# A change to a kernel

A Trainium2 kernel in raw Bass. Each change is traced through the code before it is run; then its result is given, and at the end why.

## The inputs

From the reference program:

~~~python
D_MODEL = 1024
BATCH = 1
SEQ = 256
DEPTH = 1
HEAD_DIM = 64
NSA_HEADS = 8
NSA_KV_GROUPS = 2
NSA_HPG = NSA_HEADS // NSA_KV_GROUPS
NSA_WIDTH = NSA_HEADS * HEAD_DIM
NSA_KV_COLS = NSA_KV_GROUPS * HEAD_DIM
FOX_HEADS = 8
FOX_WIDTH = FOX_HEADS * HEAD_DIM
CMP_BLOCK = 32
CMP_STRIDE = 16
CMP_HIDDEN = 256
SEL_BLOCK = 64
SEL_TOPN = 16
SEL_Q_BLOCK = 32
WINDOW = 512
Q_BLOCK = 128
N_EXPERTS = 32
TOP_K = 4
D_FF = D_MODEL
SWIGLU_LIMIT = 7.0
SWIGLU_ALPHA = 1.702
RMS_EPS = 1e-6
NEG_INF = -1e30
FORCED_SCORE = 1e9
S1 = NSA_WIDTH
S2 = S1 + 6 * NSA_KV_COLS
S3 = S2 + 3 * NSA_HEADS
S4 = S3 + 3 * FOX_WIDTH
S5 = S4 + FOX_HEADS
D_IN = S5 + 2 * D_MODEL
kernel_name = 'hybrid_nsa_fox_moe_block'
~~~

The reference program's inputs, by name, type and shape:

~~~text
x: float32 [1, 256, 1024]
g_attn: float32 [1, 1024]
w_in: float32 [1, 1024, 4896]
qn_nsa: float32 [1, 64]
kn_cmp: float32 [1, 64]
kn_sel: float32 [1, 64]
kn_win: float32 [1, 64]
pos_cmp_k: float32 [1, 32, 64]
w_ck1: float32 [1, 2048, 256]
b_ck1: float32 [1, 256]
w_ck2: float32 [1, 256, 64]
b_ck2: float32 [1, 64]
pos_cmp_v: float32 [1, 32, 64]
w_cv1: float32 [1, 2048, 256]
b_cv1: float32 [1, 256]
w_cv2: float32 [1, 256, 64]
b_cv2: float32 [1, 64]
b_nsa_gate: float32 [1, 24]
qn_fox: float32 [1, 64]
kn_fox: float32 [1, 64]
b_forget: float32 [1, 8]
w_up_nsa: float32 [1, 512, 1024]
w_up_fox: float32 [1, 512, 1024]
b_merge: float32 [1, 2048]
w_out: float32 [1, 1024, 1024]
g_mlp: float32 [1, 1024]
w_router: float32 [1, 1024, 32]
b_router: float32 [1, 32]
w_e_gate: float32 [1, 32, 1024, 1024]
b_e_gate: float32 [1, 32, 1024]
w_e_up: float32 [1, 32, 1024, 1024]
b_e_up: float32 [1, 32, 1024]
w_e_down: float32 [1, 32, 1024, 1024]
b_e_down: float32 [1, 32, 1024]
~~~

## The kernel

This version passes the check below. Parts that the changes do not touch are left out, as marked.

~~~python
from contextlib import ExitStack
import concourse.bass as bass
from concourse import mybir
ALU = mybir.AluOpType
ACT = mybir.ActivationFunctionType
F32 = mybir.dt.float32
F32R = mybir.dt.float32r
I32 = mybir.dt.int32
AX = mybir.AxisListType
P = 128
T = 256
NT = T // P
# ... lines 13 to 16 left out
HN = 8
G = 2
HF = 8
NC = 16
CMP_BLOCK, CMP_STRIDE = 32, 16
E = 32
C = 64
ROUNDS = T // C
# ... lines 25 to 28 left out
LIMIT, SWISH = 7.0, 1.702
RING = (3, 4, 5)
EX_ORDER = (7, 3, 6, 4, 5, 0, 1, 2)
EX_SLOTS = len(EX_ORDER)
IN_HEADS = EX_SLOTS
STEPS = 4
# ... lines 35 to 41 left out
def build(nc, a, out):
    with ExitStack() as ctx:
        def sb(name, shape, dt=F32):
            return ctx.enter_context(nc.sbuf_tensor(name, shape, dt))
        def sem(name):
            return ctx.enter_context(nc.semaphore(name))
        banks = [ctx.enter_context(nc.psum_tensor(f"bank{i}", [P, 512], F32)) for i in range(4)]
        bank45 = ctx.enter_context(nc.psum_tensor("bank45", [P, 2, 512], F32))
        bank67 = ctx.enter_context(nc.psum_tensor("bank67", [P, 2, 512], F32))
        PJ = [banks[0], banks[1]]
# ... lines 52 to 57 stand in the diff
        ring = sb("ring", [P, EX_SLOTS, 4096])
        spare = sb("spare", [P, 2, 4096])
        x = sb("x", [P, NT, D])
        with ExitStack() as parts:
            oT_hi = parts.enter_context(nc.sbuf_tensor("oT_hi", [P, 4, 2, T], F32R))
        xn = sb("xn", [P, NT, D])
        rows = ring[:, 7, :]
        with ExitStack() as parts:
            oT_lo = parts.enter_context(nc.sbuf_tensor("oT_lo", [P, 4, 2, T], F32R))
        with ExitStack() as parts:
            parts.enter_context(nc.sbuf_tensor("expert_rows", [P, 1536], F32))
# ... lines 69 to 80 left out
        ident = sb("ident", [P, P])
        causal = sb("causal", [P, T])
        upto = sb("upto", [P, P])
        before = upto
# ... lines 85 to 94 left out
        total_i = sb("total_i", [1, 3], I32)
# ... lines 96 to 128 left out
        e_g, e_sig, e_u, e_h, e_y = (hb(2560 + 512 * i) for i in range(5))
        e_hT = hb(5120).rearrange("p (k h s) -> p k h s", h=2, s=C)
# ... lines 131 to 146 left out
        gate = sm_(48, "p (t n) -> p t n", t=NT)
# ... lines 148 to 176 left out
        hotT = work[:, 896:1152].rearrange("p (t q) -> p t q", t=NT)
        combT = work[0:E, 1152:1408].rearrange("p (t q) -> p t q", t=NT)
        logits = work[:, 1472:1536].rearrange("p (t e) -> p t e", t=NT)
        x_in = [sem(f"x_in{t}") for t in range(NT)]
        vec_in, small_in, ebias_in, bdown_in, out_sent = map(sem, (
            "vec_in", "small_in", "ebias_in", "bdown_in", "out_sent"))
        gain_rows_in, kv_lead_in, w_c2_in, w_r_in = map(sem, ("gain_rows_in", "kv_lead_in", "w_c2_in", "w_r_in"))
        gain_turned, gain_kept = sem("gain_turned"), sem("gain_kept")
        ring_in = [sem(f"ring_in{i}") for i in range(EX_SLOTS)] + [sem("in_heads")]
        spare_in = [sem(f"spare_in{i}") for i in range(2)]
        vrow_set, pool_step, consts_made = map(sem, ("vrow_set", "pool_step", "consts_made"))
        mean_made, inv_made = sem("mean_made"), sem("inv_made")
        order_made = sem("order_made")
        v_step, a_step, v_loop_step = sem("vector_step"), sem("scalar_step"), sem("vector_loop_step")
        vec_turned, vec_kept = sem("vec_turned"), sem("vec_kept")
        xn_made, xn_turned, hT_made = sem("xn_made"), sem("xn_turned"), sem("hT_made")
        hT_hi_made, hT_lo_made = sem("hT_hi_made"), sem("hT_lo_made")
        hi_made, chunk_used = sem("hi_made"), sem("chunk_used")
        lo_made, lo_made_v = sem("low_made_by_gpsimd"), sem("low_made_by_vector")
        proj_done, proj_read_a, proj_read_v = sem("proj_done"), sem("proj_read_a"), sem("proj_read_v")
        gates_kept, gates_tanh, f_abs, f_exp, f_ln, f_neg = map(sem, (
            "gates_kept", "gates_tanh", "f_abs", "f_exp", "f_ln", "f_neg"))
        f_summed, f_placed = sem("f_summed"), sem("f_placed")
        kv_turned, blk_made, hid_done, hid_in, hid_tanh, hid_made, hid_rows, hid_turned = map(sem, (
            "kv_turned", "blk_made", "hid_done", "hid_in", "hid_tanh", "hid_made", "hid_rows", "hid_turned"))
        ck_done, ck_kept, ck_turned, ck_ready = map(sem, ("ck_done", "ck_kept", "ck_turned", "ck_ready"))
        turned, kept_a, kept_v = sem("turned"), sem("kept_a"), sem("kept_v")
        cs_done, cs_max, cs_exp, cp_made, cp_turned, cpT_made = map(sem, (
            "cs_done", "cs_max", "cs_exp", "cp_made", "cp_turned", "cpT_made"))
        s_done, s_max, p_made, p_scaled, p_turned, pT_made, o_done = map(sem, (
            "s_done", "s_max", "p_made", "p_scaled", "p_turned", "pT_made", "o_done"))
        merge_done, merge_made = sem("merge_done"), sem("merge_made")
        oT_hi_made, oT_lo_made, up_done, y_made, yT_hi_made, yT_lo_made, out_used, out_done = map(sem, (
            "oT_hi_made", "oT_lo_made", "up_done", "y_made", "yT_hi_made", "yT_lo_made", "out_used",
            "out_done"))
        squared, xn_ready, summed, lg_moved, lg_exp, comb_made = map(sem, ("squared", "xn_ready", "summed", "lg_moved", "lg_exp", "comb_made"))
        lg_done, sel_made, pos_done, route_made, comb_turned, combT_made = map(sem, (
            "lg_done", "sel_made", "pos_done", "route_made", "comb_turned", "combT_made"))
        hot_made, gathered, ex_made = sem("hot_made"), sem("gathered"), sem("ex_made")
        bias_hi_made, bias_made, sel_ready, gain_in = map(sem, ("bias_hi_made", "bias_made", "sel_ready", "gain_in"))
        last_half, load_counted = sem("last_out_half"), sem("load_counted")
        hotw_made, hotw_turned, hotT_made = sem("hotw_made"), sem("hotw_turned"), sem("hotT_made")
        half_done = {m: sem(f"expert_{m}_half_done") for m in ("gate", "up", "down")}
        mat_done = {m: sem(f"expert_{m}_done") for m in ("gate", "up", "down")}
        g_made, sig_made, up_read, eh_made, eh_turned, ehT_made = map(sem, (
# ... lines 222 to 227 stand in the diff
            + [([k[:, t] for t in range(NT)], kT, gain_of(row)) for k, kT, row in ((ks_tok, ksT, R_KS), (kw_tok, kwT, R_KW))]
        N_WIDE = len(WIDE)
        UNITS = [(fk_tok, fkT, 2 * i, gain_of(R_KF)) for i in range(4)] \
            + [(fq_tok, fqT, 2 * i, scaled[:, 20:21]) for i in range(4)]
        N_UNITS = N_WIDE + len(UNITS)
# ... lines 233 to 260 left out
        view, arrives, n_in = {}, {}, [0] * (EX_SLOTS + 1)
        for name, pieces, k, n in BLOCKS:
            s = slot_of[name]
            place = heads if s == IN_HEADS else ring[:, s, :]
# ... lines 265 to 311 left out
        def wait_block(eng, name):
            s, v = arrives[name]
            eng.wait_ge(ring_in[s], v)
        BODY = [("gate", 0, 0), ("down", 0, 1), ("down", 1, 1), ("gate", 1, 0), ("up", 0, 0), ("up", 1, 0)]
        HEAD = [("gate", 0), ("gate", 1), ("up", 0), ("up", 1)]
        def ex_place(m, h, u, first=False):
            if first:
# ... lines 319 to 324 stand in the diff
            return ap.unsqueeze(2).to_broadcast([ap.shape[0], ap.shape[1], n])
        @block.sync
        def _(sp):
            for t in range(NT):
                sp.dma_start(x[:, t, :], a["x"][0, P * t:P * t + P, :]).then_inc(x_in[t], 16)
            def load(name, pieces):
                for u, (src, c0, w) in enumerate(pieces):
                    part = slice(DH * u, DH * u + DH) if name == "up_nsa" else slice(0, P)
                    sp.dma_start(view[name][part, :, c0:c0 + w], src).then_inc(ring_in[slot_of[name]], 16)
# ... lines 334 to 336 left out
            sp.dma_start(view["kv"][:, 4:8, :], w_in[:, 4:8, C_KV:C_KV + 512]).then_inc(ring_in[slot_of["kv"]], 16)
# ... lines 338 to 356 left out
            def source(m, h, e):
                src = a[ex_src[m]][0, bass.ds(e, 1)] if not isinstance(e, int) else a[ex_src[m]][0, e:e + 1]
                return src.rearrange("o (h p k) n -> h p (o k n)", h=2, p=P)[h]
            def load_half(m, h, e, place):
                s = EX_ORDER[place % EX_SLOTS]
# ... lines 362 to 368 stand in the diff
                    for user in ex_freed[ex_place(m, h, 0, True)]:
                        sp.wait_ge(*user)
                    load_half(m, h, 0, ex_place(m, h, 0, True))
            def expert_body(base, u, last=False):
                it = base + u
                if isinstance(it, int):
                    e, e_before, now, prev = it, it - 1, it, it - 1
                else:
                    e = sp.snap(sp.to_reg(it & (E - 1)), min_val=0, max_val=E - 1)
                    e_before = sp.snap(sp.to_reg((it - 1) & (E - 1)), min_val=0, max_val=E - 1)
                    now, prev = sp.to_reg(it), sp.to_reg(it - 1)
                freed_by = [(half_done["up"], prev), (mat_done["up"], prev), (half_done["gate"], now),
                            (half_done["down"], prev), (mat_done["down"], prev), (mat_done["gate"], now)]
                for i, (m, h, back) in enumerate(BODY):
                    if last and m == "gate":
                        continue
                    place = ex_place(m, h, u - back)
                    first = isinstance(it, int) and it == 1
                    if first and place < EX_SLOTS:
                        for user in ex_freed[place]:
                            sp.wait_ge(*user)
                    elif first and (m, h) == ("up", 0):
                        sp.wait_ge(half_done["gate"], 1)
                    else:
                        sp.wait_ge(*freed_by[i])
                    load_half(m, h, e_before if back else e, place)
# ... lines 395 to 413 left out
            for u in range(1, STEPS):
                expert_body(0, u)
            with sp.Fori(STEPS, E - STEPS, STEPS) as base:
                for u in range(STEPS):
                    expert_body(base, u)
            sp.wait_ge(route_made, 1)
            total = sp.value_load(total_i[0:1, 0:1], min_val=E, max_val=ROUNDS * E)
            last_step = sp.value_load(total_i[0:1, 1:2], min_val=E - 1, max_val=ROUNDS * E - 1)
            more = sp.value_load(total_i[0:1, 2:3], min_val=0, max_val=ROUNDS * E - E)
            last_base = sp.snap(sp.to_reg(more + (E - STEPS)), min_val=E - STEPS, max_val=ROUNDS * E - STEPS)
            with sp.If(total > E):
                with sp.Fori(E - STEPS, last_base, STEPS) as base:
# ... lines 426 to 443 stand in the diff
            def step(ins):
                n[0] += 1
                ins.then_inc(pool_step, 1)
                pool.wait_ge(pool_step, n[0])
            nc.gpsimd.memset(vrow, 1.0).then_inc(vrow_set, 1)
            step(nc.gpsimd.memset(minus_half, -0.5))
            step(nc.gpsimd.memset(ident[:, :], 0.0))
            nc.gpsimd.affine_select(out=ident[:, :], in_=ident[:, :], compare_op=ALU.not_equal, fill=1.0,
                                    base=0, pattern=[[-1, P]], channel_multiplier=1).then_inc(consts_made, 1)
            step(nc.gpsimd.memset(ones[:, :], 1.0))
            nc.gpsimd.affine_select(out=upto[:, :], in_=ones[:, :], compare_op=ALU.is_ge, fill=0.0,
                                    base=0, pattern=[[1, P]], channel_multiplier=-1)
            step(nc.gpsimd.iota(causal[:, :], pattern=[[1, T]], base=0, channel_multiplier=0,
                                allow_small_or_imprecise_dtypes=True))
            nc.gpsimd.affine_select(out=causal[:, :], in_=causal[:, :], compare_op=ALU.is_ge, fill=NEG,
                                    base=P, pattern=[[-1, T]], channel_multiplier=1)
# ... lines 460 to 468 left out
            step(nc.gpsimd.affine_select(out=cmask[:, :, :], in_=cmask[:, :, :], compare_op=ALU.is_ge, fill=0.0,
                                         base=1 - CMP_BLOCK, pattern=[[P, NT], [-CMP_STRIDE, NC]], channel_multiplier=1))
            step(nc.gpsimd.iota(cneg[:, :, :], pattern=[[0, NT], [CMP_STRIDE, NC]], base=CMP_BLOCK - 1, channel_multiplier=0,
                                allow_small_or_imprecise_dtypes=True))
            nc.gpsimd.affine_select(out=cneg[:, :, :], in_=cneg[:, :, :], compare_op=ALU.is_ge, fill=NEG,
                                    base=1 - CMP_BLOCK, pattern=[[P, NT], [-CMP_STRIDE, NC]], channel_multiplier=1)
# ... lines 475 to 488 left out
            step(nc.gpsimd.affine_select(out=own_head[:, :], in_=own_head[:, :], compare_op=ALU.is_ge, fill=0.0,
                                         base=0, pattern=[[-NC, HN]], channel_multiplier=1))
            nc.gpsimd.affine_select(out=own_head[:, :], in_=own_head[:, :], compare_op=ALU.is_ge, fill=0.0,
                                    base=NC - 1, pattern=[[NC, HN]], channel_multiplier=-1)
# ... lines 493 to 509 left out
        def _(act):
            n = [0]
            def step(ins):
                n[0] += 1
                ins.then_inc(a_step, 1)
                act.wait_ge(a_step, n[0])
# ... lines 516 to 527 left out
            def keep_high_tile(t, j):
                act.wait_ge(hT_made, 2 * t + j + 1)
                k, q = slice(4 * j, 4 * j + 4), slice(P * t, P * t + P)
                nc.scalar.activation(hT_hi[:, k, q], hT[:, k, q], ACT.Copy).then_inc(hT_hi_made, 1)
            def keep_high_lead(k):
                act.wait_ge(kv_lead_in, 16)
                nc.scalar.activation(w_hi[:, k, :], view["kv"][:, k, :], ACT.Copy).then_inc(hi_made, 1)
# ... lines 535 to 548 left out
            for i in range(12):
# ... lines 550 to 569 left out
                elif b == 1:
                    nc.scalar.activation(vw[:, t], ps[:, 128:256].rearrange("p (g d) -> p g d", g=G), ACT.Copy)
                    nc.scalar.activation(gates[:, t], ps[:, 256:288], ACT.Copy).then_inc(gates_kept, 1)
                    nc.scalar.activation(sq[i % 2][:, 0:P], ps[:, 0:128], ACT.Square).then_inc(proj_read_a, 1)
                    if t == 1:
                        act.wait_ge(gates_kept, 2)
                        nc.scalar.activation(gate[:, :, :], gates[:, :, 0:24], ACT.Tanh, scale=0.5).then_inc(gates_tanh, 1)
# ... lines 577 to 581 left out
                elif b == 5:
                    nc.scalar.activation(fv[:, t], ps[:, :].rearrange("p (h d) -> p h d", h=HF), ACT.Copy).then_inc(proj_read_a, 1)
# ... lines 584 to 588 left out
            def keep_unit_a(n):
                act.wait_ge(turned, n + 1)
                if n < N_WIDE:
                    _, dst, gain = WIDE[n]
                    ins = nc.scalar.activation(dst, TB[0][:, 0:T], ACT.Copy, scale=gain)
                else:
                    _, dst, h0, gain = UNITS[n - N_WIDE]
# ... lines 596 to 615 left out
            def keep_high_o(mix):
                act.wait_ge(o_done, mix + 1)
                for j in range(2):
                    nc.scalar.activation(oT_hi[:, OT_PLACE[2 * mix + j]], OB[j].rearrange("p (k t) -> p k t", k=2),
                                         ACT.Copy).then_inc(oT_hi_made, 1)
# ... lines 621 to 634 left out
            for c in range(KD):
# ... lines 636 to 639 left out
                nc.scalar.activation(yT_hi[:, c, :], yT[:, c, :], ACT.Copy).then_inc(yT_hi_made, 1)
            for kk in range(3, KD):
# ... lines 642 to 646 left out
                if kk == 5:
                    act.wait_ge(ebias_in, 16 * 8)
                    nc.scalar.activation(bias_hi, e_bias[:, :, :], ACT.Copy).then_inc(bias_hi_made, 1)
# ... lines 650 to 660 left out
            def keep_hot(done):
                act.wait_ge(hotw_turned, done)
                nc.scalar.activation(hotT, bank45[:, 1, 0:T].rearrange("p (t q) -> p t q", t=NT), ACT.Copy).then_inc(hotT_made, 1)
            def keep_y(done):
                act.wait_ge(mat_done["down"], done)
                nc.scalar.activation(e_y, banks[3][:, :], ACT.Copy).then_inc(y_kept, 1)
            def expert(it, first):
                if not first:
                    keep_hot(it)
                    keep_y(it)
                act.wait_ge(g_made, it + 1)
                nc.scalar.activation(e_sig, e_g, ACT.Sigmoid, scale=SWISH).then_inc(sig_made, 1)
            expert(0, True)
            act.wait_ge(route_made, 1)
            total = act.value_load(total_i[0:1, 0:1], min_val=E, max_val=ROUNDS * E)
            for u in range(1, STEPS):
                expert(u, False)
            with act.Fori(STEPS, total, STEPS) as base:
# ... lines 679 to 685 stand in the diff
            def step(ins):
                n[0] += 1
                ins.then_inc(v_step, 1)
                dve.wait_ge(v_step, n[0])
            n_inv = [0]
            def inv_rms(dst, src, width):
                nc.vector.tensor_scalar(dst, src, 1.0 / width, EPS, ALU.mult, ALU.add).then_inc(mean_made, 1)
# ... lines 693 to 697 left out
            def keep_hT_tile(gain_col, bank_list, base, t):
                for j in range(2):
                    dve.wait_ge(xn_turned, base + 2 * t + j + 1)
# ... lines 701 to 707 left out
            nc.vector.tensor_copy(vcol[:, R_GA:R_GA + KD], TB[0][:, 0:KD]).then_inc(gain_kept, 1)
# ... lines 709 to 728 left out
            def head_mean(i, n_heads):
# ... lines 730 to 732 left out
                nc.vector.tensor_scalar(rrq[:, 0:n_heads], ssq[:, 0:n_heads], 1.0 / DH, EPS, ALU.mult, ALU.add).then_inc(mean_made, 1)
# ... lines 734 to 750 left out
            def make_blocks(v):
                dve.wait_ge(kv_turned, v + 1)
                tb = TB[v].rearrange("p (g t) -> p g t", g=G)
                for par in range(2):
                    lo = 64 * par
                    for half in range(2):
# ... lines 757 to 760 left out
                        dst = blk[v][lo:lo + 64, 8 * half:8 * half + 8, :, 0:NC - 1].rearrange("p m g i -> p g i m")
# ... lines 762 to 810 left out
            nc.vector.scalar_tensor_tensor(out=hflat, in0=hid_b, scalar=1.0, in1=hid_a, op0=ALU.add, op1=ALU.mult).then_inc(hid_made, 1)
            head_scale(7, 0, HF, fk_tok[:, 1, :, 0:DH])
            dve.wait_ge(f_summed, 1)
            nc.vector.tensor_tensor(before[:, :], upto[:, :], ident[:, :], ALU.subtract).then_inc(order_made, 1)
            nc.vector.tensor_copy(b_router, OB[0][:, 32:64])
            nc.vector.tensor_copy(fk_tok[:, :, :, DH], OB[0][:, 0:16].rearrange("p (t h) -> p t h", t=NT)).then_inc(f_placed, 1)
# ... lines 817 to 824 left out
            nc.vector.tensor_scalar(ck_r[0:NC, :], ck_ss[0:NC, :], 1.0 / DH, EPS, ALU.mult, ALU.add).then_inc(mean_made, 1)
# ... lines 826 to 841 left out
            def keep_unit(n):
                dve.wait_ge(turned, n + 1)
                if n < N_WIDE:
                    _, dst, gain = WIDE[n]
                    ins = nc.vector.tensor_scalar(dst, TB[1][:, 0:T], gain, None, ALU.mult)
                else:
                    _, dst, h0, gain = UNITS[n - N_WIDE]
# ... lines 849 to 882 left out
            def row_max(i, u):
# ... lines 884 to 890 left out
                nc.vector.tensor_tensor_reduce(sm[u][:, P:384], S[u][:, P:384], mask[:, :], scale, -NEG * 2,
                                               ALU.add, ALU.min, nmx[:, u, 1:2]).then_inc(s_max, 1)
            def keep_pT(m):
                dve.wait_ge(p_turned, m + 1)
                nc.vector.tensor_copy(prT[m % 2], TB[m % 2][:, 0:384]).then_inc(pT_made, 1)
# ... lines 896 to 933 left out
            for c in range(KD):
# ... lines 935 to 940 left out
                nc.vector.tensor_tensor(yT[:, c, :], yT[:, c, :], tmp_up, ALU.add).then_inc(y_made, 1)
# ... lines 942 to 956 left out
            for m in range(2):
                nc.vector.scalar_tensor_tensor(out=bias_parts[:, m, :], in0=bias_hi[:, m, :], scalar=less_hi[:, 0:1],
                                               in1=e_bias[:, m, :], op0=ALU.mult, op1=ALU.add).then_inc(bias_made, 1)
# ... lines 960 to 964 left out
            def mean_of(t):
                nc.vector.tensor_scalar(rr[:, t:t + 1], ss[:, t:t + 1], 1.0 / D, EPS, ALU.mult, ALU.add).then_inc(mean_made, 1)
# ... lines 967 to 999 left out
            nc.vector.tensor_tensor(chosen, above[:, :, :], count, ALU.add).then_inc(sel_made, 1)
# ... lines 1001 to 1010 left out
            for t in range(NT):
                nc.vector.scalar_tensor_tensor(out=hot[:, t, :, :], in0=slot_no[:, :].unsqueeze(1).to_broadcast([P, 2, C]), scalar=1.0,
                                               in1=above[:, t, 0:2].unsqueeze(2).to_broadcast([P, 2, C]),
                                               op0=ALU.add, op1=ALU.is_equal).then_inc(hot_made, 1)
# ... lines 1015 to 1017 left out
            for t in range(NT):
                last = nc.vector.tensor_tensor(rt[:, :, :, t], above[:, t, :].unsqueeze(1).to_broadcast([P, ROUNDS, E]),
                                               col(round_off[:, :], E), ALU.add)
            for t in range(NT):
                last = nc.vector.tensor_copy(rt[:, :, :, 2 + t], comb[:, t, :].unsqueeze(1).to_broadcast([P, ROUNDS, E]))
            step(last)
            dve.wait_ge(load_counted, 1)
            step(nc.vector.tensor_reduce(tot[:, 0:1], S[1][:, 0:E], AX.X, ALU.max))
            step(nc.vector.tensor_scalar(tot[:, 1:2], tot[:, 0:1], float(C), None, ALU.is_gt))
            for r in range(2, ROUNDS):
                step(nc.vector.scalar_tensor_tensor(out=tot[:, 1:2], in0=tot[:, 0:1], scalar=float(C * r), in1=tot[:, 1:2],
                                                    op0=ALU.is_gt, op1=ALU.add))
            step(nc.vector.tensor_scalar(tot[:, 2:3], tot[:, 1:2], float(E), float(E), ALU.mult, ALU.add))
# ... lines 1031 to 1037 stand in the diff
                    ins.then_inc(v_loop_step, 1)
                    dve.wait_ge(v_loop_step, it * CHAIN + k[0])
                rv = route[:, :].rearrange("p (s j) -> p s j", j=4)
                rcols = rv[:, it:it + 4, :] if isinstance(it, int) else rv[:, bass.ds(it, 4), :]
# ... lines 1042 to 1048 stand in the diff
                            j = 4 * (2 + i) + t
                            last = nc.vector.tensor_scalar(hot[:, t, i, :], slot_no[:, :], now[:, j:j + 1], None, ALU.is_equal)
                        last.then_inc(hot_made, 1)
                if not first:
                    dve.wait_ge(hotw_turned, it)
                for t in range(NT):
# ... lines 1055 to 1067 stand in the diff
                chain(nc.vector.scalar_tensor_tensor(out=e_u, in0=e_u, scalar=1.0, in1=e_g, op0=ALU.add, op1=ALU.mult))
                dve.wait_ge(sig_made, it + 1)
                nc.vector.tensor_tensor(e_h.rearrange("q (k p) -> q p k", k=4), e_u.rearrange("q (p k) -> q p k", k=4),
                                        e_sig.rearrange("q (p k) -> q p k", k=4), ALU.mult).then_inc(eh_made, 1)
                assert k[0] == CHAIN
            def keep_hT(done):
                dve.wait_ge(eh_turned, done)
                nc.vector.tensor_copy(e_hT, bank45[:, 0, :].rearrange("p (k h s) -> p k h s", h=2, s=C)).then_inc(ehT_made, 1)
            def next_sel(it, u):
                e1 = (it + 1) & (E - 1)
                sel = sel_cols[:, :, e1:e1 + 1] if isinstance(e1, int) else sel_cols[:, :, bass.ds(e1, 1)]
                dve.wait_ge(half_done["up"], it)
                nc.vector.tensor_copy(e_sel[:, (u + 1) % 2, :].rearrange("p (h s) -> p h s", h=2),
                                      sel.to_broadcast([P, 2, C])).then_inc(sel_ready, 1)
            def keep_x(i, u):
                if u % 2 == 0:
                    dst, c = ex_tail, 4
                else:
                    dst, c = ex_lead[((u + 1) // 2) % 2], 0
                dve.wait_ge(gathered, i + 2)
                nc.vector.tensor_tensor(dst, banks[0][:, :].rearrange("p (k s) -> p k s", s=2 * C),
                                        col(gain_m[:, c:c + 4], 2 * C), ALU.mult).then_inc(ex_made, 1)
            def add_rows(i):
                for j in range(4):
                    t, h = j // 2, j % 2
                    dve.wait_ge(spread_done, i * 4 + j + 1)
                    ins = nc.vector.tensor_tensor(x[:, t, 512 * h:512 * h + 512], x[:, t, 512 * h:512 * h + 512],
                                                  bank67[:, j % 2, :], ALU.add)
                    ins.then_inc(added if t == 0 else rows_added, 1)
            dve.wait_ge(gain_in, 16)
            keep_x(-1, -1)
            dve.wait_ge(comb_turned, 1)
            nc.vector.tensor_copy(combT, bank45[0:E, 1, T:2 * T].rearrange("p (t q) -> p t q", t=NT)).then_inc(combT_made, 1)
            expert(0, 0, True)
            dve.wait_ge(route_made, 1)
# ... lines 1103 to 1113 stand in the diff
            def turn_rows(src, t, bank_list):
                for j in range(2):
                    for k in range(4):
                        c = P * (4 * j + k)
                        last = nc.tensor.transpose(bank_list[2 * t + j][:, P * k:P * k + P], src[:, t, c:c + P], ident[:, :])
                    last.then_inc(xn_turned, 1)
            pe.wait_ge(consts_made, 1)
            for _ in range(10):
                mm(OB[0][:, 0:P], ident[:, :], ident[:, :], start=True, stop=True)
            pe.wait_ge(gain_rows_in, 16)
            nc.tensor.transpose(TB[0][:, 0:KD], vrow[0:KD, :], ident[0:KD, 0:KD]).then_inc(gain_turned, 1)
# ... lines 1125 to 1160 left out
            nc.tensor.transpose(TB[0][:, 0:R_ALL], vrow[:, :], ident[0:R_ALL, 0:R_ALL]).then_inc(vec_turned, 1)
# ... lines 1162 to 1186 left out
            nc.tensor.transpose(S[0][:, P:2 * P], hid_a, ident[:, :]).then_inc(hid_turned, 1)
# ... lines 1188 to 1192 left out
            mm(OB[0][:, 8:16], upto[:, :], fb[:, 1, :], start=False, stop=True).then_inc(f_summed, 1)
# ... lines 1194 to 1210 left out
            def turn_heads(n):
# ... lines 1212 to 1216 left out
                else:
                    src, dst, h0, gain = UNITS[n - N_WIDE]
# ... lines 1219 to 1397 left out
            def keep_warm(n, bank=S[0]):
                for _ in range(n):
                    mm(bank[:, 0:P], ident[:, :], ones[:, :], start=True, stop=True)
# ... lines 1401 to 1403 left out
            mm(TB[1][:, 0:E], before[:, :], chosen[:, 0, :], start=True, stop=True)
            mm(TB[1][:, E:2 * E], ones[:, :], chosen[:, 0, :], start=True, stop=False)
            mm(TB[1][:, E:2 * E], before[:, :], chosen[:, 1, :], start=False, stop=True).then_inc(pos_done, 1)
            mm(S[1][:, 0:E], ones[:, :], chosen[:, 0, :], start=True, stop=False)
            mm(S[1][:, 0:E], ones[:, :], chosen[:, 1, :], start=False, stop=True).then_inc(load_counted, 1)
            def gather(n, half, newest):
                if newest:
                    pe.wait_ge(hot_made, n)
                for k in range(4):
                    c = P * (4 * half + k)
                    for t in range(NT):
# ... lines 1415 to 1428 stand in the diff
                    mm(bank[:, :], e_sel[:, u % 2, :], bias_parts[:, (m == "up") * 1, :], start=True, stop=False)
                for k in range(4):
                    kk = 4 * h + k
                    for half in range(2):
                        last = mm(bank[C * half:C * half + C, :], lhs(kk), w[:, k, 512 * half:512 * half + 512],
                                  start=(kk == 0 and m == "down"), stop=(kk == KD - 1))
                last.then_inc((half_done, mat_done)[h][m], 1)
            def scatter(i, t, biases=False):
                if biases and t == 0:
                    pe.wait_ge(combT_made, 1)
                    pe.wait_ge(bdown_in, 16)
                if t == 0:
                    pe.wait_ge(y_kept, i + 1)
                    pe.wait_ge(hotT_made, i + 1)
                    if not (isinstance(i, int) and i == 0):
                        pe.wait_ge(rows_added, i * 2)
                for h in range(2):
                    if t == 1:
                        pe.wait_ge(added, i * 2 + h + 1)
                    if biases:
                        mm(bank67[:, h, :], combT[:, t, :], b_down[:, 512 * h:512 * h + 512], start=True, stop=False)
                    mm(bank67[:, h, :], hotT[C * h:C * h + C, t, :], e_y[C * h:C * h + C, :], start=not biases, stop=True).then_inc(spread_done, 1)
            def x_of(u):
                c = C * (u % 2)
                return lambda kk: (ex_lead[(u // 2) % 2][:, kk, c:c + C] if kk < 4 else ex_tail[:, kk - 4, c:c + C])
            def h_of(kk):
                return e_hT[:, kk % 4, kk // 4, :]
            def turn_hot(done):
                pe.wait_ge(hotw_made, done)
                for t in range(NT):
                    last = nc.tensor.transpose(bank45[:, 1, P * t:P * t + P], hotw[:, t, :, :].rearrange("p u s -> p (u s)"), ident[:, :])
                last.then_inc(hotw_turned, 1)
            def turn_h(done):
                pe.wait_ge(eh_made, done)
# ... lines 1463 to 1495 stand in the diff
            pe.wait_ge(comb_made, 1)
            for t in range(NT):
                last = nc.tensor.transpose(bank45[0:E, 1, T + P * t:T + P * t + P], comb[:, t, :], ident[:, :])
            last.then_inc(comb_turned, 1)
            pe.wait_ge(bias_made, 2)
            keep_warm(2)
            expert(0, 0, True)
            pe.wait_ge(route_made, 1)
            total = pe.value_load(total_i[0:1, 0:1], min_val=E, max_val=ROUNDS * E)
            last_step = pe.value_load(total_i[0:1, 1:2], min_val=E - 1, max_val=ROUNDS * E - 1)
            for u in range(1, STEPS):
                expert(0, u)
            more = pe.value_load(total_i[0:1, 2:3], min_val=0, max_val=ROUNDS * E - E)
            last_base = pe.snap(pe.to_reg(more + (E - STEPS)), min_val=E - STEPS, max_val=ROUNDS * E - STEPS)
            with pe.Fori(STEPS, last_base, STEPS) as base:
# ... lines 1511 to 1526 stand in the diff
        'w_e_down', 'b_e_down']
def kernel(**inputs):
    import numpy as _np
    import concourse.bacc as _bacc
    from concourse import mybir as _mybir
# ... lines 1532 to 1542 left out
~~~

## The check

Each version is built for the chip and then run in the instruction-level simulator with its race detector on. The run must end, and the outputs must be finite and agree with the reference within bounds. A version can fail by a data race, a semaphore race, a deadlock, NaN or inf, wrong values, a read of memory that it has not written, or a refusal by the build. The simulator fills memory that was never written with NaN and refuses most reads of bytes that still belong to an earlier tile. The race detector takes semaphore waits and drains, with what follows from them, as order. Queue order serves between TensorE's matmuls and transposes, except in the row-tile case below; on another engine it does not order a compute instruction's write after an earlier compute instruction's read, whatever the distance. It also counts as data races, when nothing orders them, two engines on one PSUM bank and 32-partition quadrant, reads included; two matmuls from different row tiles of one tiling mode into one bank and quadrant; and two Pool instructions in which different Q7 cores both read or both write the same 16 partitions, the cores being counted from each operand's start partition. A wait on an engine's compute instruction covers its earlier compute instructions. Most reads of SBUF or PSUM bytes last written under another tensor's name are refused, padding included.

## Change 1, to the kernel above

~~~diff
--- before.py
+++ after.py
@@ -52,6 +52,7 @@
         S = [banks[2], banks[3]]
         TB = [bank45[:, 0, :], bank45[:, 1, :]]
         OB = [bank67[:, 0, :], bank67[:, 1, :]]
+        LAST_BANKS = [OB, [banks[1], banks[2]]]
         with ExitStack() as parts:
             w_hi, w_lo = (parts.enter_context(nc.sbuf_tensor(n, [P, KD, 512], F32R)) for n in ("w_hi", "w_lo"))
             hT_hi, hT_lo = (parts.enter_context(nc.sbuf_tensor(n, [P, KD, T], F32R)) for n in ("hT_hi", "hT_lo"))
@@ -222,6 +223,7 @@
             "g_made", "sig_made", "up_read", "eh_made", "eh_turned", "ehT_made"))
         y_kept, spread_done, added, rows_added = map(sem, (
             "y_kept", "spread_done", "added", "rows_added"))
+        last_down, last_spread, last_added = sem("last_down_half"), sem("last_spread"), sem("last_added")
         def gain_of(r):
             return vcol[:, r:r + 1]
         WIDE = [([q_tok[:, t, i] for t in range(NT)], qT[:, i, :], scaled[:, 16 + i:17 + i]) for i in range(4)] \
@@ -319,6 +321,9 @@
                 return HEAD.index((m, h))
             i = [(bm, bh) for bm, bh, _ in BODY].index((m, h))
             return len(BODY) * (u + BODY[i][2]) - 2 + i
+        LEFT_OUT = [ex_place("gate", h, 0) for h in range(2)]
+        def left_out(place):
+            return sum(place > left and (place - left) % EX_SLOTS == 0 for left in LEFT_OUT)
         fills = len(BODY) * STEPS // EX_SLOTS
         ex_src = {"gate": "w_e_gate", "up": "w_e_up", "down": "w_e_down"}
         def col(ap, n):
@@ -362,7 +367,7 @@
                 sp.dma_start(ring[:, s, :], source(m, h, e)).then_inc(ring_in[s], 16)
             def load_spares():
                 for h in range(2):
-                    sp.dma_start(spare[:, h, :], source("gate", h, E - 1)).then_inc(spare_in[h], 16)
+                    sp.dma_start(spare[:, h, :], source("gate", h, E - STEPS)).then_inc(spare_in[h], 16)
             def expert_head(first, end):
                 for m, h in HEAD[first:end]:
                     sp.wait_ge(vrow_set, 1)
@@ -426,18 +431,18 @@
                     for u in range(STEPS):
                         expert_body(base, u)
             for u in range(STEPS):
-                expert_body(last_base, u, u == STEPS - 1)
+                expert_body(last_base, u, u == 0)
             sp.wait_ge(mat_done["up"], last_step)
             load_half("down", 0, E - 1, ex_place("down", 0, STEPS - 1))
             sp.wait_ge(half_done["gate"], total)
             load_half("down", 1, E - 1, ex_place("down", 1, STEPS - 1))
-            for t in range(NT):
-                if t == 0:
-                    sp.wait_ge(added, total + total)
-                else:
-                    sp.wait_ge(rows_added, total + total)
-                sp.dma_start(out[0, P * t:P * t + P, :], x[:, t, :]).then_inc(out_sent, 16)
-            sp.wait_ge(out_sent, 32)
+            xo = x[:, :, :].rearrange("p t (h c n) -> p t h c n", h=2, c=2)
+            for c in range(2):
+                for t in range(NT):
+                    sp.wait_ge(last_added, 2 * NT * c + 2 * t + 2)
+                    dst = out[0, P * t:P * t + P, :].rearrange("p (h c n) -> p h c n", h=2, c=2)
+                    sp.dma_start(dst[:, :, c, :], xo[:, t, :, c, :]).then_inc(out_sent, 16)
+            sp.wait_ge(out_sent, 64)
         @block.gpsimd
         def _(pool):
             n = [0]
@@ -679,7 +684,9 @@
                 for u in range(STEPS):
                     expert(base + u, False)
             keep_hot(total)
-            keep_y(total)
+            for c in range(2):
+                act.wait_ge(last_down, c + 1)
+                nc.scalar.activation(e_y[:, 256 * c:256 * c + 256], banks[3][:, 256 * c:256 * c + 256], ACT.Copy).then_inc(y_kept, 1)
         @block.vector
         def _(dve):
             n = [0]
@@ -1031,7 +1038,7 @@
             nc.vector.tensor_scalar(tot[:, 3:4], tot[:, 2:3], -1.0, None, ALU.add)
             step(nc.vector.tensor_scalar(tot[:, 4:5], tot[:, 2:3], -float(E), None, ALU.add))
             nc.vector.tensor_copy(total_i[:, :], tot[0:1, 2:5]).then_inc(route_made, 1)
-            def expert(it, u, first):
+            def expert(it, u, first, ends=False):
                 k = [0]
                 def chain(ins):
                     k[0] += 1
@@ -1042,7 +1049,8 @@
                 chain(nc.vector.tensor_copy(now.rearrange("p (s j) -> p s j", j=4), rcols))
                 if not first:
                     keep_hT(it)
-                keep_x(it, u)
+                if not ends:
+                    keep_x(it, u)
                 if u % 2 == 0:
                     for t in range(NT):
                         for i in range(2):
@@ -1055,13 +1063,23 @@
                     last = nc.vector.tensor_scalar(hotw[:, t, :, :], slot_no[:, :].unsqueeze(1).to_broadcast([P, 2, C]),
                                                    now[:, t:t + 1], now[:, 2 + t:3 + t], ALU.is_equal, ALU.mult)
                 last.then_inc(hotw_made, 1)
-                if not first:
+                if not first and not ends:
                     next_sel(it, u)
                 dve.wait_ge(mat_done["gate"], it + 1)
                 nc.vector.tensor_scalar(e_g, banks[1][:, :], LIMIT, None, ALU.min).then_inc(g_made, 1)
                 if not first:
                     add_rows(it - 1)
                 dve.wait_ge(mat_done["up"], it + 1)
+                if ends:
+                    dve.wait_ge(sig_made, it + 1)
+                    for i in range(2):
+                        rows_u, rows_g, rows_s, up = (w.rearrange("q (p k) -> q p k", k=4)[:, :, 2 * i:2 * i + 2]
+                                                      for w in (e_u, e_g, e_sig, banks[2][:, :]))
+                        step(nc.vector.tensor_scalar(rows_u, up, LIMIT, -LIMIT, ALU.min, ALU.max))
+                        step(nc.vector.scalar_tensor_tensor(out=rows_u, in0=rows_u, scalar=1.0, in1=rows_g, op0=ALU.add, op1=ALU.mult))
+                        nc.vector.tensor_tensor(e_h.rearrange("q (k p) -> q p k", k=4)[:, :, 2 * i:2 * i + 2], rows_u, rows_s,
+                                                ALU.mult).then_inc(eh_made, 1)
+                    return
                 nc.vector.tensor_scalar(e_u, banks[2][:, :], LIMIT, -LIMIT, ALU.min, ALU.max).then_inc(up_read, 1)
                 dve.wait_ge(up_read, it + 1)
                 dve.wait_ge(g_made, it + 1)
@@ -1103,11 +1121,24 @@
             total = dve.value_load(total_i[0:1, 0:1], min_val=E, max_val=ROUNDS * E)
             for u in range(1, STEPS):
                 expert(u, u, False)
-            with dve.Fori(STEPS, total, STEPS) as base:
+            more = dve.value_load(total_i[0:1, 2:3], min_val=0, max_val=ROUNDS * E - E)
+            last_base = dve.snap(dve.to_reg(more + (E - STEPS)), min_val=E - STEPS, max_val=ROUNDS * E - STEPS)
+            with dve.Fori(STEPS, last_base, STEPS) as base:
                 for u in range(STEPS):
                     expert(base + u, u, False)
-            keep_hT(total)
-            add_rows(dve.value_load(total_i[0:1, 1:2], min_val=E - 1, max_val=ROUNDS * E - 1))
+            for u in range(STEPS):
+                expert(last_base + u, u, False, u == STEPS - 1)
+            for i in range(2):
+                dve.wait_ge(eh_turned, total + i)
+                nc.vector.tensor_copy(e_hT[:, 2 * i:2 * i + 2], bank45[:, 0, 256 * i:256 * i + 256].rearrange(
+                    "p (k h s) -> p k h s", h=2, s=C)).then_inc(ehT_made, 1)
+            for c in range(2):
+                for t in range(NT):
+                    for h in range(2):
+                        dve.wait_ge(last_spread, 2 * NT * c + 2 * t + h + 1)
+                        o = 512 * h + 256 * c
+                        nc.vector.tensor_tensor(x[:, t, o:o + 256], x[:, t, o:o + 256], LAST_BANKS[t][h][:, 256 * c:256 * c + 256],
+                                                ALU.add).then_inc(last_added, 1)
         @block.tensor
         def _(pe):
             mm = nc.tensor.matmul
@@ -1415,14 +1446,14 @@
                         last = mm(banks[0][:, P * k:P * k + P], xn[:, t, c:c + P], hot[:, t, :, :].rearrange("p u s -> p (u s)"),
                                   start=(t == 0), stop=(t == NT - 1))
                 last.then_inc(gathered, 1)
-            def product(m, h, bank, lhs, it, base, u, first=False, kept=False, left_out=0):
-                if kept:
+            def product(m, h, bank, lhs, it, base, u, first=False, in_last=False):
+                place = ex_place(m, h, u, first)
+                if in_last and place in LEFT_OUT:
                     pe.wait_ge(spare_in[h], 16)
                     w = spare[:, h, :].rearrange("p (k n) -> p k n", k=4)
                 else:
-                    place = ex_place(m, h, u, first)
-                    s, nth = EX_ORDER[place % EX_SLOTS], place // EX_SLOTS + 1
-                    pe.wait_ge(ring_in[s], n_in[s] + 16 * (nth - left_out) + base * (16 * fills // STEPS))
+                    s, nth = EX_ORDER[place % EX_SLOTS], place // EX_SLOTS + 1 - (left_out(place) if in_last else 0)
+                    pe.wait_ge(ring_in[s], n_in[s] + 16 * nth + base * (16 * fills // STEPS))
                     w = ring[:, s, :].rearrange("p (k n) -> p k n", k=4)
                 if h == 0 and m != "down":
                     pe.wait_ge(sel_ready, it + 1)
@@ -1463,33 +1494,33 @@
                 for k in range(4):
                     last = nc.tensor.transpose(bank45[:, 0, P * k:P * k + P], e_h[:, P * k:P * k + P], ident[:, :])
                 last.then_inc(eh_turned, 1)
-            def expert(base, u, first=False, last=False):
+            def expert(base, u, first=False, in_last=False):
                 it = base + u
                 if u % 2 == 0:
                     pe.wait_ge(ex_made, it + 1)
                 if not first:
                     pe.wait_ge(g_made, it)
-                product("gate", 0, banks[1], x_of(u), it, base, u, first, last)
+                product("gate", 0, banks[1], x_of(u), it, base, u, first, in_last)
                 if not first:
                     turn_h(it)
                 if u % 2 == 0:
                     gather(None, 1, False)
-                else:
+                elif not (in_last and u == STEPS - 1):
                     gather(it + 3, 0, True)
                 if not first:
                     turn_hot(it)
                     pe.wait_ge(ehT_made, it)
-                    product("down", 0, banks[3], h_of, it - 1, base, u - 1)
-                    product("down", 1, banks[3], h_of, it - 1, base, u - 1)
+                    product("down", 0, banks[3], h_of, it - 1, base, u - 1, False, in_last)
+                    product("down", 1, banks[3], h_of, it - 1, base, u - 1, False, in_last)
                 if u % 2 == 0:
                     pe.wait_ge(ex_made, it + 2)
-                product("gate", 1, banks[1], x_of(u), it, base, u, first, last)
+                product("gate", 1, banks[1], x_of(u), it, base, u, first, in_last)
                 if not first:
                     scatter(it - 1, 0, isinstance(it, int) and it == 3)
-                product("up", 0, banks[2], x_of(u), it, base, u, first)
+                product("up", 0, banks[2], x_of(u), it, base, u, first, in_last)
                 if not first:
                     scatter(it - 1, 1, isinstance(it, int) and it == 3)
-                product("up", 1, banks[2], x_of(u), it, base, u, first)
+                product("up", 1, banks[2], x_of(u), it, base, u, first, in_last)
             pe.wait_ge(xn_ready, 1)
             keep_warm(3)
             gather(2, 0, True)
@@ -1511,16 +1542,44 @@
                 for u in range(STEPS):
                     expert(base, u)
             for u in range(STEPS):
-                expert(last_base, u, False, u == STEPS - 1)
+                expert(last_base, u, False, True)
             pe.wait_ge(g_made, total)
-            keep_warm(10, banks[1])
-            turn_h(total)
-            turn_hot(total)
-            pe.wait_ge(ehT_made, total)
-            product("down", 0, banks[3], h_of, None, total, -1)
-            product("down", 1, banks[3], h_of, None, total, -1, left_out=1)
-            scatter(last_step, 0)
-            scatter(last_step, 1)
+            keep_warm(6, banks[1])
+            for i in range(2):
+                pe.wait_ge(eh_made, total + i)
+                for k in range(2 * i, 2 * i + 2):
+                    last = nc.tensor.transpose(bank45[:, 0, P * k:P * k + P], e_h[:, P * k:P * k + P], ident[:, :])
+                last.then_inc(eh_turned, 1)
+                if i == 0:
+                    turn_hot(total)
+            w_last = []
+            for h in range(2):
+                place = ex_place("down", h, STEPS - 1)
+                s, nth = EX_ORDER[place % EX_SLOTS], place // EX_SLOTS + 1 - left_out(place)
+                w_last.append((s, n_in[s] + 16 * nth + last_base * (16 * fills // STEPS)))
+            for c in range(2):
+                for i in range(2):
+                    if c == 0:
+                        pe.wait_ge(ehT_made, total + i)
+                    for h in range(2):
+                        s, v = w_last[h]
+                        if c == 0 and i == 0:
+                            pe.wait_ge(ring_in[s], v)
+                        w = ring[:, s, :].rearrange("p (k n) -> p k n", k=4)
+                        for k in range(2 * i, 2 * i + 2):
+                            for half in range(2):
+                                o = 512 * half + 256 * c
+                                last = mm(banks[3][C * half:C * half + C, 256 * c:256 * c + 256], h_of(4 * h + k), w[:, k, o:o + 256],
+                                          start=(i == 0 and h == 0 and k == 0), stop=(i == 1 and h == 1 and k == 3))
+                last.then_inc(last_down, 1)
+            pe.wait_ge(hotT_made, total)
+            pe.wait_ge(rows_added, last_step + last_step)
+            for c in range(2):
+                pe.wait_ge(y_kept, total + c)
+                for t in range(NT):
+                    for h in range(2):
+                        mm(LAST_BANKS[t][h][:, 256 * c:256 * c + 256], hotT[C * h:C * h + C, t, :], e_y[C * h:C * h + C, 256 * c:256 * c + 256],
+                           start=True, stop=True).then_inc(last_spread, 1)
 _INS = ['x', 'g_attn', 'w_in', 'qn_nsa', 'kn_cmp', 'kn_sel', 'kn_win', 'pos_cmp_k', 'w_ck1', 'b_ck1', 'w_ck2', 'b_ck2',
         'pos_cmp_v', 'w_cv1', 'b_cv1', 'w_cv2', 'b_cv2', 'b_nsa_gate', 'qn_fox', 'kn_fox', 'b_forget', 'w_up_nsa',
         'w_up_fox', 'b_merge', 'w_out', 'g_mlp', 'w_router', 'b_router', 'w_e_gate', 'b_e_gate', 'w_e_up', 'b_e_up',
~~~

### Trace

1. Hunks in order.
- `LAST_BANKS` names `bank67[:,0]`, `bank67[:,1]`, `banks[1]`, `banks[2]`.
- New semaphores `last_down`, `last_spread`, `last_added`.
- `LEFT_OUT`, `left_out(place)`: ring fill counts.
- `load_spares`: gate weights of expert `E - STEPS` = 28.
- SP tail: gate loads skipped at u = 0; four output DMAs on `last_added`.
- ACT tail: two half copies `banks[3]` to `e_y`, on `last_down`.
- DVE `expert` gains `ends`: skips `keep_x`, `next_sel`; splits `e_h` in halves, no `up_read`.
- DVE tail: loop ends at `last_base`; half copies of `bank45[:,0]`; eight adds.
- PE `product`, `expert`: `in_last` replaces `kept`, `left_out`; last odd gather skipped.
- PE tail: split transposes, split down product, eight scatter matmuls.

2. Ring places. `ex_place` gives 6(u + back) − 2 + i. With `total` = 32, `last_base` = 28, `last_step` = 31. `LEFT_OUT` = [−2, 1], which are indices 6 and 1 modulo 8. The last group uses places −2 to 21, the tail's down halves 23 and 24. `left_out` is 1 at places 6, 14, 22 and 9, 17, and 0 at 23 and 24. Slot index 1 receives fills nth 1, 2, 3 at places 1, 9, 17; with place 1 skipped, the waits become 1 and 2. Index 6: place −2 has nth 0, place 6 has nth 1 and becomes 0, place 14 becomes 1. `fills` = 24 // 8 = 3, so each step of `base` adds 12. The counts match the loads that SP issues.

3. Spare contents. `last_base` = `more` + 28 and `more` = `total` − 32, a multiple of 32, so `last_base & 31` = 28, the expert that `load_spares` loads. In `product`, `place in LEFT_OUT` is not met by a down call: down with u − 1 = −1 gives 6·0 − 2 + 1 = −1 and 0, neither in the list. Only gate at u = 0 takes the spare. The call of `load_spares` is left out.

4. Slot release on SP. Each load waits for the user of place − 8. Place 6 (down 1, it = 29) waits `mat_done["down"]` ≥ 28; with −2 skipped its previous user is place −10, gate 0 of it = 27, earlier on PE. Place 9 (up 1, it = 29) waits `mat_done["gate"]` ≥ 29; its previous user is place −7, also earlier. The tail load at 23 waits `mat_done["up"]` ≥ 31, covering place 15 (up 1, it = 30). The load at 24 waits `half_done["gate"]` ≥ 32, which now covers place 16, gate 0 of it = 31, read from the ring. Both releases are exact.

5. Skipped DVE and PE work at it = 31. `keep_x(31, 3)` waited `gathered` ≥ 33, the gather that PE now skips; both go together. PE waits `ex_made` only for even u, at most 30 + 2 = 32, given by `keep_x(30, 2)` after `keep_x(-1, -1)` and it = 0 to 30. `sel_ready` for it = 31 comes from `next_sel(30, 2)`, which stays. `up_read` for it = 31 has no remaining waiter in the printed lines. `step` uses the static `v_step` count outside the loop, and `chain` there needs 31·CHAIN + 1: 31·CHAIN supplied by the full experts before it, and 1 by its own instruction. No wait is starved.

6. Ends branch. `e_g` is written earlier on DVE; `dve.wait_ge(sig_made, 32)` follows ACT's wait on `g_made` ≥ 32, so the read is ordered. `eh_made` stands at 31 before it = 31 and goes to 32 and 33, matching `pe.wait_ge(eh_made, total + i)`. Half i writes `e_h` columns 256i to 256i + 255, which are the transposes k = 2i, 2i + 1. Values and counts agree.

7. Does anything keep PE's second pair of transposes apart from DVE's first copy out of `bank45[:, 0]`? The counts:
- PE, i = 0: wait `eh_made` ≥ 32, write `bank45[:, 0, 0:256]`, `eh_turned` = 32, then `turn_hot(32)` into `bank45[:, 1]`.
- PE, i = 1: wait `eh_made` ≥ 33 only, write `bank45[:, 0, 256:512]`, `eh_turned` = 33.
- DVE, i = 0: `dve.wait_ge(eh_turned, total + 0)`, read `bank45[:, 0, 0:256]`, `ehT_made` = 32.
`eh_made` = 33 comes from the DVE instruction before the copy, so it says nothing of the copy's end. `hotw_made` ≥ 32 in `turn_hot` is older still. PE's first wait on `ehT_made` ≥ 32 stands in the down loop, after the i = 1 transposes. DVE's copy does not wait for `eh_turned` ≥ 33. `bank45[:, 0, :]` is 512 fp32 values, one 2 KiB bank, and both accesses span all 128 partitions. The Trainium skill, "PSUM — Partial Sum Buffer", states that a different address in the same bank and quadrant still collides. A TensorE write and a VectorE read therefore share one bank unordered, whichever runs first.

8. Down product in `banks[3]`. For c = 0, `start` holds at i = h = k = 0 for both `half` values, which write different quadrants; the group ends before c = 1 starts, and the c = 1 start clears bits, not data, so the sums are right. `last_down` = 1 releases ACT's read of `banks[3][:, 0:256]`. PE goes on to c = 1 with no wait: `ehT_made` and `ring_in` waits are under `c == 0`, and `pe.wait_ge(y_kept, total + c)` comes only after both halves. ACT's read and PE's writes to columns 256 to 511 are a second unordered pair in one bank.

9. Last scatter. `LAST_BANKS[t][h]` gives four distinct banks, and each bank sees a single row tile h. For c = 1, PE waits only `y_kept` ≥ 33 and writes columns 256 to 511 of the four banks, while DVE's c = 0 adds read columns 0 to 255 after `last_spread` 1 to 4. PE never waits on `last_added`. This is a third pair of the same kind. Earlier readers are covered: `banks[2]` by `eh_made` ≥ 33, `banks[1]` by `g_made` ≥ 32, `bank67` by `rows_added` ≥ 62.

10. Output. `last_added` runs 1 to 8 in (c, t, h) order; the waits 2, 4, 6, 8 cover both h of each (c, t). Each DMA reads columns 512h + 256c onward, disjoint from the later adds, and four DMAs give `out_sent` = 64.

11. Weighing. Ring counts, spare contents and semaphore totals close in steps 2 to 6 and 10. Three cross-engine pairs on one PSUM bank have no semaphore order on any schedule. The first met is step 7, PE's transposes into `bank45[:, 0, 256:512]` against DVE's copy from `bank45[:, 0, 0:256]`; `banks[3]` and `LAST_BANKS` follow. The run is forecast to fail with a data race of the PSUM bank kind.

Verdict before the run: it fails with a data race (chance of passing: 4 in 100).

### Result

The version failed with a data race.

~~~text
PsumBankConflict: PSUM bank conflict (core 0): PE WRITE(bank45) and the earlier DVE READ(bank45) both use PSUM bank 4, partitions 0-31, and nothing orders them: the earlier instruction is DVE instruction #929 and engine PE is only synchronized with DVE instructions through #928.
Prior Instruction I-2698 : DVE TensorCopy wait:S[eh_turned]>=R[DVE_tmp_load_total_i_2087] out=[dt.float32@heads_set+5120:[[7200, 128], [1, 256]]] in=[dt.float32@bank45_set:[[1024, 128], [1, 256]]]  update:S[ehT_made]++1
Current Instruction I-5568 :  PE Matmult wait:S[eh_made]>=R[PE_tmp_5565] out=[dt.float32@bank45_set+256:[[1024, 128], [1, 128]]] in=[dt.float32@ident_set:[[128, 128], [1, 128]], dt.float32@heads_set+4352:[[7200, 128], [1, 128]]] start_tensor_calc=True stop_tensor_calc=True is_transpose=True tile_size=(128, 128) tile_position=(0, 0) 
~~~

## Trying a fix

Step 7 found this fault: PE's write at `bank45_set+256` waits only on `eh_made`, while DVE instruction #929, the TensorCopy that raises `ehT_made`, reads the same bank 4. PE is synchronized only through #928. Steps 8 and 9 name the same slip in `banks[3]` and `LAST_BANKS`; each second half needs another free bank.

~~~diff
--- before.py
+++ after.py
@@ -53,5 +53,7 @@
         TB = [bank45[:, 0, :], bank45[:, 1, :]]
         OB = [bank67[:, 0, :], bank67[:, 1, :]]
-        LAST_BANKS = [OB, [banks[1], banks[2]]]
+        LAST_BANKS = [[OB, [banks[1], banks[2]]], [TB, [banks[0], banks[3]]]]
+        LAST_TURNED = [TB[0], banks[0]]
+        LAST_DOWN = [banks[3], banks[0]]
         with ExitStack() as parts:
             w_hi, w_lo = (parts.enter_context(nc.sbuf_tensor(n, [P, KD, 512], F32R)) for n in ("w_hi", "w_lo"))
@@ -687,5 +689,5 @@
             for c in range(2):
                 act.wait_ge(last_down, c + 1)
-                nc.scalar.activation(e_y[:, 256 * c:256 * c + 256], banks[3][:, 256 * c:256 * c + 256], ACT.Copy).then_inc(y_kept, 1)
+                nc.scalar.activation(e_y[:, 256 * c:256 * c + 256], LAST_DOWN[c][:, 256 * c:256 * c + 256], ACT.Copy).then_inc(y_kept, 1)
         @block.vector
         def _(dve):
@@ -1131,5 +1133,5 @@
             for i in range(2):
                 dve.wait_ge(eh_turned, total + i)
-                nc.vector.tensor_copy(e_hT[:, 2 * i:2 * i + 2], bank45[:, 0, 256 * i:256 * i + 256].rearrange(
+                nc.vector.tensor_copy(e_hT[:, 2 * i:2 * i + 2], LAST_TURNED[i][:, 256 * i:256 * i + 256].rearrange(
                     "p (k h s) -> p k h s", h=2, s=C)).then_inc(ehT_made, 1)
             for c in range(2):
@@ -1138,5 +1140,5 @@
                         dve.wait_ge(last_spread, 2 * NT * c + 2 * t + h + 1)
                         o = 512 * h + 256 * c
-                        nc.vector.tensor_tensor(x[:, t, o:o + 256], x[:, t, o:o + 256], LAST_BANKS[t][h][:, 256 * c:256 * c + 256],
+                        nc.vector.tensor_tensor(x[:, t, o:o + 256], x[:, t, o:o + 256], LAST_BANKS[c][t][h][:, 256 * c:256 * c + 256],
                                                 ALU.add).then_inc(last_added, 1)
         @block.tensor
@@ -1549,5 +1551,5 @@
                 pe.wait_ge(eh_made, total + i)
                 for k in range(2 * i, 2 * i + 2):
-                    last = nc.tensor.transpose(bank45[:, 0, P * k:P * k + P], e_h[:, P * k:P * k + P], ident[:, :])
+                    last = nc.tensor.transpose(LAST_TURNED[i][:, P * k:P * k + P], e_h[:, P * k:P * k + P], ident[:, :])
                 last.then_inc(eh_turned, 1)
                 if i == 0:
@@ -1570,5 +1572,5 @@
                             for half in range(2):
                                 o = 512 * half + 256 * c
-                                last = mm(banks[3][C * half:C * half + C, 256 * c:256 * c + 256], h_of(4 * h + k), w[:, k, o:o + 256],
+                                last = mm(LAST_DOWN[c][C * half:C * half + C, 256 * c:256 * c + 256], h_of(4 * h + k), w[:, k, o:o + 256],
                                           start=(i == 0 and h == 0 and k == 0), stop=(i == 1 and h == 1 and k == 3))
                 last.then_inc(last_down, 1)
@@ -1579,5 +1581,5 @@
                 for t in range(NT):
                     for h in range(2):
-                        mm(LAST_BANKS[t][h][:, 256 * c:256 * c + 256], hotT[C * h:C * h + C, t, :], e_y[C * h:C * h + C, 256 * c:256 * c + 256],
+                        mm(LAST_BANKS[c][t][h][:, 256 * c:256 * c + 256], hotT[C * h:C * h + C, t, :], e_y[C * h:C * h + C, 256 * c:256 * c + 256],
                            start=True, stop=True).then_inc(last_spread, 1)
 _INS = ['x', 'g_attn', 'w_in', 'qn_nsa', 'kn_cmp', 'kn_sel', 'kn_win', 'pos_cmp_k', 'w_ck1', 'b_ck1', 'w_ck2', 'b_ck2',
~~~

Each second half now uses a bank nobody reads. `banks[0]` is free after `keep_x(30, 2)`, covered by `eh_made`, and again after `ehT_made` reaches `total + 1`. `y_kept` at `total + 1`, `hotT_made` and `ehT_made` free both `TB` banks, `banks[0]` and `banks[3]` before the c = 1 scatter. No semaphore count changes, and every scatter bank keeps one row tile. The risk left is a hidden fault in the left-out lines, such as where the spares are loaded. Chance of passing: 86 in 100.

The patched version passed the check.

The run confirms that giving each second half its own bank clears the reported conflict; the patched version was not run on a chip. The patch cures the fault in the simulator, adds no wait and gives up none of the change's overlap. The same slip in `banks[3]` and `LAST_BANKS` is mended with it, but no run tested those hunks alone. The note before the diff says that each second half needs another free bank; that is one cure and not the only one, since a wait that orders the second write and the first half's read would also do.

## Why change 1 failed

The rule, stated in the message and in the Trainium skill, "PSUM — Partial Sum Buffer": two engines on one bank and 32-partition quadrant need an order, even at disjoint columns. Before the change, `turn_h` raised `eh_turned` only after all four transposes, so `keep_hT` read a finished bank.

A run on a chip could go wrong: by that page, accesses that overlap in time raise `PSUM_COLLISION` (status 1004) and colliding reads mostly return wrong data (not run).

The trace in hindsight. Step 7 decided it and named the reported pair by its real cause. Step 4 has two false statements. "Place 6 (down 1, it = 29) waits `mat_done["down"]` ≥ 28": it is i = 2 of `BODY`, so `freed_by[2]` gives `half_done["gate"]` ≥ 29. "place −10, gate 0 of it = 27": −10 = 6·(−2) − 2 + 4, which is up 0 of it = 26. The release still holds, since that product precedes gate 0 of it = 28 on PE. Step 3 rested on the left-out call of `load_spares`. The patched version leaves the ring and spare code unchanged and passes in the simulator. The message names neither pair of steps 8 and 9, and neither was run with only the reported pair mended.

To carry over. When a TensorE-write and evacuate stage is split into column halves so that they overlap, check that the halves share no bank and quadrant, or that a wait orders the second write and the first half's read, either one first. Disjoint columns of one bank and quadrant still collide when the two accesses overlap in time.
